# A change to a kernel

A Trainium2 kernel in Tile for eight cores. Each change is traced through the code before it is run; then its result is given, and at the end why.

## The reference

~~~python
import jax, jax.numpy as jnp
from jax import lax
import numpy as np
D_MODEL = 2048
BATCH = 1
SEQ = 256
DEPTH = 1
GLA_HEADS = 4
GLA_KEY_DIM = D_MODEL // 2
GLA_VALUE_DIM = D_MODEL
GLA_HEAD_K = GLA_KEY_DIM // GLA_HEADS
GLA_HEAD_V = GLA_VALUE_DIM // GLA_HEADS
GK_RANK = 16
GATE_LOGIT_NORMALIZER = 16.0
CHUNK = 64
CONV_WIDTH = D_MODEL
CONV_K = 3
FFN_HIDDEN = ((8 * D_MODEL + 3 * 256 - 1) // (3 * 256)) * 256
EPS = 1e-6
IN_SPLITS = [
    GLA_KEY_DIM,
    GLA_KEY_DIM,
    GLA_VALUE_DIM,
    GLA_VALUE_DIM,
    GK_RANK,
    CONV_WIDTH,
    CONV_WIDTH,
    CONV_WIDTH,
    D_MODEL,
    D_MODEL,
]
IN_COLS = int(sum(IN_SPLITS))
SPLIT_IDX = [int(i) for i in np.cumsum(IN_SPLITS)[:-1]]
kernel_name = "hybrid_gla_shortconv_gated_merge"
def rmsnorm(x, w):
    xf = x.astype(jnp.float32)
    y = xf * lax.rsqrt(jnp.mean(xf * xf, axis=-1, keepdims=True) + EPS)
    return (y * w.astype(jnp.float32)).astype(x.dtype)
def gla_chunked(q, k, v, log_g):
    b_, s, h, dk = q.shape
    dv = v.shape[-1]
    n = s // CHUNK
    f32 = jnp.float32
    def chunks(t):
        return t.astype(f32).reshape(b_, n, CHUNK, h, t.shape[-1]).transpose(1, 0, 3, 2, 4)
    qc = chunks(q) * (dk ** -0.5)
    kc = chunks(k)
    vc = chunks(v)
    gc = chunks(log_g)
    bcum = jnp.cumsum(gc, axis=3)
    b_last = bcum[..., -1:, :]
    q_dec = qc * jnp.exp(bcum)
    k_dec = kc * jnp.exp(-bcum)
    k_to_end = kc * jnp.exp(b_last - bcum)
    causal = jnp.tril(jnp.ones((CHUNK, CHUNK), dtype=bool))
    scores = jnp.einsum('nbhik,nbhjk->nbhij', q_dec, k_dec)
    scores = jnp.where(causal, scores, 0.0)
    o_intra = jnp.einsum('nbhij,nbhjv->nbhiv', scores, vc)
    def step(state, inp):
        q_d, k_e, v_n, decay = inp
        o_inter = jnp.einsum('bhik,bhkv->bhiv', q_d, state)
        state = state * decay[:, :, 0, :, None] + jnp.einsum('bhjk,bhjv->bhkv', k_e, v_n)
        return state, o_inter
    state0 = jnp.zeros((b_, h, dk, dv), f32)
    _, o_inter = lax.scan(step, state0, (q_dec, k_to_end, vc, jnp.exp(b_last)))
    o = o_intra + o_inter
    return o.transpose(1, 0, 3, 2, 4).reshape(b_, s, h, dv)
def causal_depthwise_conv(u, w):
    s = u.shape[1]
    up = jnp.pad(u, ((0, 0), (CONV_K - 1, 0), (0, 0)))
    return sum(up[:, j:j + s, :] * w[j] for j in range(CONV_K))
def hybrid_mixer(h, w_in, w_gk_up, b_gk_up, gla_norm_w, conv_w, w_out):
    b_, s, _ = h.shape
    proj = jnp.einsum('bsd,de->bse', h, w_in)
    (q, k, v, g_out, gk_low, gate_b, gate_c, xc, merge_a, merge_b) = jnp.split(proj, SPLIT_IDX, axis=-1)
    gk = jnp.einsum('bsr,rk->bsk', gk_low, w_gk_up) + b_gk_up
    log_g = jax.nn.log_sigmoid(gk.astype(jnp.float32)) / GATE_LOGIT_NORMALIZER
    o = gla_chunked(q.reshape(b_, s, GLA_HEADS, GLA_HEAD_K),
                    k.reshape(b_, s, GLA_HEADS, GLA_HEAD_K),
                    v.reshape(b_, s, GLA_HEADS, GLA_HEAD_V),
                    log_g.reshape(b_, s, GLA_HEADS, GLA_HEAD_K))
    o = rmsnorm(o, gla_norm_w).astype(h.dtype)
    y_a = (o * jax.nn.silu(g_out.reshape(b_, s, GLA_HEADS, GLA_HEAD_V))).reshape(b_, s, GLA_VALUE_DIM)
    y_b = gate_b * causal_depthwise_conv(gate_c * xc, conv_w)
    merged = jax.nn.sigmoid(merge_a) * y_a + jax.nn.sigmoid(merge_b) * y_b
    return jnp.einsum('bse,ed->bsd', merged, w_out)
def swiglu(h, w_gate_up, w_down):
    gu = jnp.einsum('bsd,df->bsf', h, w_gate_up)
    gate, up = jnp.split(gu, [FFN_HIDDEN], axis=-1)
    return jnp.einsum('bsf,fd->bsd', jax.nn.silu(gate) * up, w_down)
def setup_float32(seed: int = 0) -> dict:
    key = jax.random.key(0)
    ks = jax.random.split(key, 12)
    f32 = jnp.float32
    nrm = lambda k, shape, scale: jax.random.normal(k, shape, f32) * scale
    return {
        "x": nrm(ks[0], (BATCH, SEQ, D_MODEL), 1.0),
        "mix_norm_w": 1.0 + nrm(ks[1], (DEPTH, D_MODEL), 0.02),
        "w_in": nrm(ks[2], (DEPTH, D_MODEL, IN_COLS), D_MODEL ** -0.5),
        "w_gk_up": nrm(ks[3], (DEPTH, GK_RANK, GLA_KEY_DIM), GK_RANK ** -0.5),
        "b_gk_up": nrm(ks[4], (DEPTH, GLA_KEY_DIM), 0.1),
        "gla_norm_w": 1.0 + nrm(ks[5], (DEPTH, GLA_HEAD_V), 0.02),
        "conv_w": nrm(ks[6], (DEPTH, CONV_K, CONV_WIDTH), CONV_K ** -0.5),
        "w_out": nrm(ks[7], (DEPTH, D_MODEL, D_MODEL), D_MODEL ** -0.5),
        "ffn_norm_w": 1.0 + nrm(ks[8], (DEPTH, D_MODEL), 0.02),
        "w_gate_up": nrm(ks[9], (DEPTH, D_MODEL, 2 * FFN_HIDDEN), D_MODEL ** -0.5),
        "w_down": nrm(ks[10], (DEPTH, FFN_HIDDEN, D_MODEL), FFN_HIDDEN ** -0.5),
        "final_norm_w": 1.0 + nrm(ks[11], (D_MODEL,), 0.02),
    }
def reference_float32(x, mix_norm_w, w_in, w_gk_up, b_gk_up, gla_norm_w, conv_w, w_out,
              ffn_norm_w, w_gate_up, w_down, final_norm_w):
    h = x
    for l in range(DEPTH):
        h = h + hybrid_mixer(rmsnorm(h, mix_norm_w[l]), w_in[l], w_gk_up[l], b_gk_up[l],
                             gla_norm_w[l], conv_w[l], w_out[l])
        h = h + swiglu(rmsnorm(h, ffn_norm_w[l]), w_gate_up[l], w_down[l])
    return rmsnorm(h, final_norm_w)
_drawn_inputs = setup_float32
def setup_float32(seed=0):
    import zlib
    import numpy as np
    out = dict(_drawn_inputs(seed))
    spreads = {}
    factors = {'b_gk_up': 4.433, 'gla_norm_w': 8.0, 'ffn_norm_w': 4.424, 'final_norm_w': 2.909}
    for name, (base, spread) in spreads.items():
        noise = np.random.default_rng([zlib.crc32(name.encode()), seed]).standard_normal(out[name].shape)
        drawn = base * np.exp(spread * noise) if base else spread * noise
        out[name] = __import__('jax').numpy.asarray(drawn.astype(out[name].dtype))
    for name, factor in factors.items():
        out[name] = (out[name] * factor).astype(out[name].dtype)
    return out
def setup_inputs():
    return {k: jnp.asarray(v).astype(jnp.bfloat16) for k, v in setup_float32(0).items()}
def reference(**inputs):
    out = reference_float32(**{k: v.astype(jnp.float32) for k, v in inputs.items()})
    return jax.tree.map(lambda v: v.astype(jnp.bfloat16), out)
~~~

## The kernel

This version passes the check below. Lines that stand in the diff are not repeated here, as marked.

~~~python
import numpy as np
import concourse.bass as bass
from concourse import mybir
from concourse.masks import make_identity
BF = mybir.dt.bfloat16
F32 = mybir.dt.float32
AF = mybir.ActivationFunctionType
ALU = mybir.AluOpType
ET = mybir.EngineType
EPS = 1e-6
ALL8 = ("core_a", "core_b", "hbm")
def input_shard_spec():
    return {
        "b_gk_up": (None, ("core_a", "core_b")),
        "w_gk_up": (None, None, ("core_a", "core_b")),
        "conv_w": (None, None, ALL8),
        "ffn_norm_w": (None, ALL8),
        "gla_norm_w": (None, "hbm"),
        "final_norm_w": (ALL8,),
        "w_out": (None, None, ALL8),
        "w_down": (None, None, ALL8),
    }
def kernel(tc, ins, outs):
    nc = tc.nc
    out = outs[0]
    x, w_in, w_gu = ins["x"], ins["w_in"], ins["w_gate_up"]
    RG = [list(range(8))]
    mm, act, dve, pool_e, sp = nc.tensor.matmul, nc.scalar.activation, nc.vector, nc.gpsimd, nc.sync
    SYNC = mybir.DependencyInfo(mybir.DependencyClass.Sync, mybir.DependencyReason.DATA)
    sb_cm = tc.sbuf_pool(name="sb", bufs=1)
    ps_cm = tc.psum_pool(name="ps", bufs=1)
    with sb_cm as sb, ps_cm as ps:
        def T(shape, dt, name, tag=None):
            return sb.tile(shape, dt, name=name, tag=tag or name)
        def acc(shape, dt=F32, name="acc"):
            return ps.tile(shape, dt, name=name, tag="acc", bufs=5)
        def sm(shape, dt=F32, name="sm"):
            return ps.tile(shape, dt, name=name, tag="sm", bufs=3)
        scr = T([128, 8, 2, 256], BF, "scr")
        ssr = T([8, 2, 256], BF, "ssr")
        mr0 = T([128, 8, 2, 128], BF, "mr0")
        mr1 = [T([128, 8, 128], BF, f"mr1{b}") for b in range(2)]
# ... lines 43 to 49 stand in the diff
                tc.manual_schedule(engines={ET.PE, ET.Activation, ET.DVE, ET.SP, ET.Pool}):
            sems = list(cc.sems)
            def bcast(dst, src, pat):
                s = sems.pop(0)
# ... lines 54 to 76 stand in the diff
                tiles = []
                for i in range(2):
                    tl = T([128, 8, n], BF, f"{name}{i}")
                    wload(tl[:], kview(w_in, i * 8, (i + 1) * 8, bass.ds(pid * n + col0, n)))
                    tiles.append(tl)
                return lambda k, a=0, b=n: tiles[k // 8][:, k % 8, a:b]
            def group1(name, col0, n):
                tl = T([128, 16, n], BF, name)
# ... lines 85 to 94 stand in the diff
            Wgb = group("wgb", 6160, 256)
            Wma = group1("wma", 12304, 256)
            Wg = group1("wg", 4096, 256)
            wo = [T([128, 8, 256], BF, f"wo{i}", tag=f"wv{i}") for i in range(2)]
# ... lines 99 to 105 stand in the diff
                for s in range(8):
# ... lines 107 to 118 stand in the diff
                    wload(gu1[i][:, :, s_ * 384:s_ * 384 + 320], kview(w_gu, i * 8, i * 8 + 8, bass.ds(pid * 704 + s_ * 5632 + 384, 320)))
            wd = [T([128 if c < 5 else 64, 8, 256], BF, f"wd{c}", tag=["wqk0", "wqk1", "wmb0", "wmb1", "wgb0", "wgb1"][c]) for c in range(6)]
            wdv = ins["w_down"][0, :, :].rearrange("(r f) n -> f r n", r=8)
            for c in range(6):
                n = 128 if c < 5 else 64
                wload(wd[c][:], wdv[c * 128:c * 128 + n, :, :])
            fnw = ins["final_norm_w"]
            wfb = T([128, 256], BF, "wfb")
            wload(wfb[:], fnw[None, :].broadcast(0, 128) if hasattr(fnw[None, :], "broadcast") else fnw[None, :].to_broadcast([128, 256]))
            ident = T([128, 128], BF, "ident")
            make_identity(nc, ident[:])
            epsb = T([128, 1], F32, "epsb")
            pool_e.memset(epsb[:], EPS)
            crow2 = T([12, 128], BF, "crow2")
            wgk = T([16, 256], BF, "wgk")
            ones = T([128, 128], BF, "ones")
            pool_e.memset(ones[:], 1.0)
            pool_e.dma_start(out=wgk[:], in_=ins["w_gk_up"][0, :, :])
            pool_e.dma_start(out=crow2[0:2, :], in_=ins["b_gk_up"][0, :].rearrange("(k p) -> k p", p=128))
            pool_e.dma_start(out=crow2[2:4, :], in_=ins["gla_norm_w"][0, :].rearrange("(k p) -> k p", p=128))
            pool_e.dma_start(out=crow2[4:10, :], in_=ins["conv_w"][0, :, :].rearrange("j (k p) -> (j k) p", p=128))
            pool_e.dma_start(out=crow2[10:12, :], in_=ins["ffn_norm_w"][0, :].rearrange("(k p) -> k p", p=128))
            zeros = T([128, 256], F32, "zeros")
            pool_e.memset(zeros[:], 0.0)
            cps = sm([128, 16], BF, "cps")
            nc.tensor.transpose(cps[:], crow[:, :], ident[0:16, 0:16])
            cw = T([128, 16], F32, "cw")
            dve.tensor_copy(cw[:], cps[:])
            pm = T([8, 128], BF, "pm")
            xT = [T([128, 8, 256], BF, f"xT{h}") for h in range(2)]
            xTn = [T([128, 8, 256], BF, f"xTn{h}") for h in range(2)]
            ss = [[T([128, 1], F32, f"ss{t}{h}") for h in range(2)] for t in range(2)]
            junk = T([128, 1024], BF, "junk")
            junk2 = T([128, 1024], BF, "junk2")
            rs = [T([128, 1], F32, f"rs{t}") for t in range(2)]
            def rstd_of(dst, tmp, a, n):
                act(tmp, a, AF.Ln, scale=1.0 / n, bias=epsb[:])
                act(dst, tmp, AF.Exp, scale=-0.5)
            for h in range(2):
                for t in range(2):
                    tp = acc([128, 8, 128], BF, "tpx")
                    for k in range(8):
                        nc.tensor.transpose(tp[:, k, :], xs[t][h][:, k * 128:(k + 1) * 128], ident[:])
                    if (t, h) != (0, 1):
                        dve.tensor_tensor(xT[h][:, :, t * 128:(t + 1) * 128], tp[:],
                                          cw[:, h * 8:h * 8 + 8, None].to_broadcast([128, 8, 128]), op=ALU.mult)
                    else:
                        for k in range(8):
                            act(xT[h][:, k, t * 128:(t + 1) * 128], tp[:, k, :], AF.Copy, scale=cw[:, 8 + k:9 + k])
            for h in range(2):
                act(junk[:], xs[0][h][:], AF.Square, accum_out=ss[0][h][:])
                dve.scalar_tensor_tensor(junk2[:], xs[1][h][:], 1.0, xs[1][h][:], op0=ALU.mult, op1=ALU.mult,
                                         accum_out=ss[1][h][:])
            dgh = [T([128, 128], BF, f"dgh{t}") for t in range(2)]
            dgl = [T([128, 128], BF, f"dgl{t}") for t in range(2)]
            for t in range(2):
                tmp = T([128, 1], F32, f"rtmp{t}")
                dve.tensor_tensor(tmp[:], ss[t][0][:], ss[t][1][:], op=ALU.add)
                rstd_of(rs[t][:], tmp[:], tmp[:], 2048)
                dve.tensor_scalar(dgh[t][:], ident[:], rs[t][:], None, op0=ALU.mult)
                dve.scalar_tensor_tensor(dgl[t][:], ident[:], rs[t][:], dgh[t][:], op0=ALU.mult, op1=ALU.subtract)
            def xk(k, a=0, b=256):
# ... lines 181 to 214 stand in the diff
            gklT = T([16, 256], BF, "gklT")
            act(gklT[:], gkp[:], AF.Copy)
            cps2 = sm([128, 12], BF, "cps2")
# ... lines 218 to 233 stand in the diff
            for d in range(2):
                act(za[:, d, :], psgk[:, d, :], AF.Abs, bias=cw2[:, d:d + 1])
                dve.tensor_scalar(zm[:, d, :], psgk[:, d, :], cw2[:, d:d + 1], 0.0, op0=ALU.add, op1=ALU.min)
            act(za[:], za[:], AF.Exp, scale=-1.0)
            act(za[:], za[:], AF.Ln, bias=1.0)
            dve.tensor_tensor(zm[:], zm[:], za[:], op=ALU.subtract)
            for d in range(2):
                dve.tensor_tensor_scan(B[:, d, :], zm[:, d, :], zeros[:], 0.0, op0=ALU.add, op1=ALU.add)
            pM = T([128, 2], F32, "pM")
            dve.tensor_scalar(pM[:], B[:, :, 191], 1.0 / 16, None, op0=ALU.mult)
# ... lines 244 to 249 stand in the diff
            Bf = Bc[:].rearrange("p d c f -> p d (c f)")
            act(ek[:], Bf, AF.Exp, scale=-1.0 / 16)
            act(eq[:], Bf, AF.Exp, scale=1.0 / 16)
# ... lines 253 to 264 stand in the diff
                uu = T([128, 256], F32, f"u{b}")
                dve.tensor_tensor(uu[:], p[:], xc[b][:], op=ALU.mult)
                u.append(uu)
            def conv(b):
                c1 = T([128, 256], F32, f"cv{b}")
                w0, w1, w2 = (cw2[:, 4 + 2 * j + b:5 + 2 * j + b] for j in range(3))
                dve.tensor_scalar(c1[:], u[b][:], w2, None, op0=ALU.mult)
                dve.scalar_tensor_tensor(c1[:, 1:], u[b][:, :255], w1, c1[:, 1:], op0=ALU.mult, op1=ALU.add)
                dve.scalar_tensor_tensor(c1[:, 2:], u[b][:, :254], w0, c1[:, 2:], op0=ALU.mult, op1=ALU.add)
                cv.append(c1)
            qd = T([128, 2, 256], BF, "qd")
            kd = T([128, 2, 256], BF, "kd")
            ke = T([128, 2, 128], BF, "ke")
            kr = scr[:, bass.ds(hk, 1), :, :].rearrange("p a b f -> p (a b) f")
            qr = scr[:, bass.ds(hd, 1), :, :].rearrange("p a b f -> p (a b) f")
            dve.tensor_tensor(kd[:], kr, ek[:], op=ALU.mult)
            dve.scalar_tensor_tensor(qd[:], qr, 1.0 / 16, eq[:], op0=ALU.mult, op1=ALU.mult)
            dve.tensor_tensor(ke[:], kr[:, :, 0:128], ee[:], op=ALU.mult)
            tmb = []
            def mb_mm(b):
                p = colmm(Wmb, b * 128, name="pmb")
                tt = T([128, 256], F32, f"tmb{b}", tag=["x01", "x10"][b])
                act(tt[:], p[:], AF.Copy)
                tmb.append(tt)
            mb_mm(0)
            psc = sm([128, 384], F32, "psc")
            for j, (kt, ks, qs) in enumerate(((kd, 0, 0), (kd, 128, 128), (ke, 0, 128))):
                for d in range(2):
                    mm(psc[:, j * 128:(j + 1) * 128], lhsT=kt[:, d, ks:ks + 128], rhs=qd[:, d, qs:qs + 128],
                       start=(d == 0), stop=(d == 1))
            S = T([128, 384], BF, "S")
            dve.tensor_copy(S[:], psc[:])
            S2 = T([128, 2, 128], BF, "S2")
            pool_e.affine_select(S2[:], S[:, 0:256].rearrange("p (a f) -> p a f", a=2), pattern=[[0, 2], [1, 128]],
                                 compare_op=ALU.is_ge, fill=0.0, base=0, channel_multiplier=-1)
            conv(0)
            conv(1)
            mb_mm(1)
            pso = sm([128, 2, 256], F32, "pso")
            for b in range(2):
                bs = slice(b * 128, b * 128 + 128)
                mm(pso[:, b, 0:128], lhsT=vt[0][:, bs], rhs=S2[:, 0, :], start=True, stop=True)
                mm(pso[:, b, 128:256], lhsT=vt[0][:, bs], rhs=S[:, 256:384], start=True, stop=False)
                mm(pso[:, b, 128:256], lhsT=vt[1][:, bs], rhs=S2[:, 1, :], start=False, stop=True)
            sqo = T([128, 2, 256], BF, "sqo", tag="qk")
            act(sqo[:], pso[:], AF.Square)
            osb = T([128, 2, 256], F32, "osb", tag="junk")
# ... lines 312 to 322 stand in the diff
                    sss = T([1, 2, 256], BF, "sss")
# ... lines 324 to 329 stand in the diff
                prs = sm([128, 256], F32, "prs")
                for a in range(2):
                    mm(prs[:], lhsT=pm[:], rhs=ssr[:, a, :], start=(a == 0), stop=(a == 1))
                ro = T([128, 256], F32, "ro", tag="rb")
                rstd_of(ro[:], ro[:], prs[:], 512)
                nc.scalar.preload_act_table_set("silu_and_others")
                for b in range(2):
                    act(tmb[b][:], tmb[b][:], AF.Tanh, scale=0.5)
                for b in range(2):
                    y = T([128, 256], F32, f"ya{b}", tag=f"xc{b}")
                    dve.scalar_tensor_tensor(y[:], osb[:, b, :], cw2[:, 2 + b:3 + b], ro[:], op0=ALU.mult, op1=ALU.mult)
                    ya.append(y)
            mg0 = T([128, 2, 128], BF, "mg0")
            mg1 = [T([128, 128], BF, f"mg1{b}") for b in range(2)]
            def ma_act(b, t, p):
                ta = T([128, 128], F32, f"ta{b}{t}", tag=f"ta{b}")
                act(ta[:], p[:], AF.Tanh, scale=0.5)
                return ta
            def g_mm(b, t):
                p = colmm(Wg, b * 128, t0=t * 128, t1=t * 128 + 128, name="pg")
                sg = T([128, 128], F32, f"sg{b}{t}", tag=f"sg{b}")
                act(sg[:], p[:], AF.Silu)
                return sg
            def merge(b, t, ta, sg, dst):
# ... lines 354 to 368 stand in the diff
                sg = g_mm(b, 1)
                merge(b, 1, ta, sg, mg1[b][:])
                bcast(mr1[b][:], mg1[b][:], "R p f -> S p R f")
            nc.scalar.preload_act_table_set("natural_log_exp_and_others")
            pxo = sm([128, 2, 256], BF, "pxo")
            for t in range(2):
                for b in range(2):
                    nc.tensor.transpose(pxo[:, b, t * 128:(t + 1) * 128], xo[:, t, b * 128:(b + 1) * 128], ident[:])
            xoT = T([128, 2, 256], F32, "xoT", tag="junk2")
            dve.tensor_copy(xoT[:], pxo[:])
            xwT = T([128, 2, 256], F32, "xwT", tag="za")
            wf5 = T([128, 2], F32, "wf5")
            dve.tensor_scalar(wf5[:], cw2[:, 10:12], 0.5, None, op0=ALU.mult)
            for b in range(2):
                dve.tensor_scalar(xwT[:, b, :], xoT[:, b, :], cw2[:, 10 + b:11 + b], None, op0=ALU.mult)
            hs = [T([128, 2, 128], BF, f"hs{t}") for t in range(2)]
            h1 = [T([128, 2, 128], F32, f"h1{t}", tag=["qd", "kd"][t]) for t in range(2)]
            ab = [T([128, 2, 128], BF, f"ab{t}") for t in range(2)]
            hsq = [T([128, 2, 128], BF, f"hsq{t}") for t in range(2)]
            def wout_mm(p, t, db, bs, first, last):
                n = 0
                for b in bs:
                    for r in range(8):
                        rhs = mr0[:, r, b, :] if t == 0 else mr1[b][:, r, :]
                        mm(p[:], lhsT=wo[r // 4][:, (r * 2 + b) % 8, db * 128:db * 128 + 128], rhs=rhs,
                           start=(first and n == 0), stop=(last and n == 8 * len(bs) - 1))
# ... lines 395 to 401 stand in the diff
                bcast(hr[:, t], hs[t][:], "R p b f -> S p R b f")
                act(hsq[t][:], h1[t][:], AF.Square)
            ph = [acc([128, 128], F32, f"ph{b}") for b in range(2)]
            for db in range(2):
                wout_mm(ph[db], 0, db, (0, 1), True, True)
                wout_evac(0, db, ph[db])
            wout_post(0)
            ph1 = [acc([128, 128], F32, f"ph{b}") for b in range(2)]
            for db in range(2):
                wout_mm(ph1[db], 1, db, (0,), True, False)
            for db in range(2):
                wout_mm(ph1[db], 1, db, (1,), False, True)
                wout_evac(1, db, ph1[db])
            wout_post(1)
            hss = [T([1, 2, 128], BF, f"hss{t}") for t in range(2)]
            def hsum(t):
                p = sm([1, 128], F32, "phs")
                for b in range(2):
                    mm(p[:], lhsT=ones[:, 0:1], rhs=hsq[t][:, b, :], start=(b == 0), stop=(b == 1))
                act(hss[t][:, 0, :], p[:], AF.Copy)
                dve.tensor_tensor(hss[t][:, 1, :], p[:], hss[t][:, 0, :], op=ALU.subtract)
                bcast(hsr[t][:].rearrange("r a f -> r (a f)"), hss[t][:].rearrange("r a f -> r (a f)"), "R p f -> S (R p) f")
            hsum(0)
            hsum(1)
            h1n = [T([128, 256], F32, f"h1n{t}", tag=f"u{t}") for t in range(2)]
            rhx = T([128, 2, 129], F32, "rhx")
            rt = [rhx[:, t, 128:129] for t in range(2)]
            def hnat(t):
                p = sm([128, 256], BF, "phn")
                for db in range(2):
                    nc.tensor.transpose(p[:, db * 128:(db + 1) * 128], ab[t][:, db, :], ident[:])
                dve.tensor_tensor(h1n[t][:], p[:], xo[:, t, :], op=ALU.add)
            def hrstd(t):
                p = sm([128, 132], F32, "prh")
                for a in range(2):
                    mm(p[:, 0:128], lhsT=ones[0:8, :], rhs=hsr[t][:, a, :], start=(a == 0), stop=(a == 1))
                for a in range(2):
                    mm(p[:, 128:129], lhsT=hsr[t][:, a, :], rhs=ones[0:8, 0:1], start=(a == 0), stop=(a == 1))
                rstd_of(rhx[:, t, :], rhx[:, t, :], p[:, 0:129], 2048)
                if t == 1:
                    nc.scalar.preload_act_table_set("silu_and_others")
            def gw(c, k):
                return gp0[k // 8][:, k % 8, c * 128:c * 128 + 128] if c < 3 else gu1[k // 8][:, k % 8, (c - 3) * 128:(c - 2) * 128]
            def uw(c, k):
                return up0[k // 8][:, k % 8, c * 128:c * 128 + 128] if c < 3 else gu1[k // 8][:, k % 8, 384 + (c - 3) * 128:384 + (c - 2) * 128]
            def gu_mm(p, wf, sl):
                for k in range(16):
                    if sl is None:
                        mm(p[:], lhsT=wf(k), rhs=hr[:, :, k // 2, k % 2, :], start=(k == 0), stop=(k == 15))
                    else:
                        mm(p[:, sl * 128:(sl + 1) * 128], lhsT=wf(k), rhs=hr[:, sl, k // 2, k % 2, :],
                           start=(k == 0), stop=(k == 15))
            aT = [T([128 if c < 5 else 64, 256], BF, f"aT{c}", tag=f"aT{c % 3}") for c in range(6)]
            def glu(c, pg, pu):
                n = 128 if c < 5 else 64
                gt = T([128, 256], F32, f"gt{c}", tag=["eq", "ek"][c % 2])
                dve.tensor_tensor(gt[:n, :].rearrange("p (t f) -> p t f", t=2), pg.rearrange("p (t f) -> p t f", t=2),
                                  rhx[:n, :, 0:128], op=ALU.mult)
                act(gt[:n, :], gt[:n, :], AF.Silu)
                dve.tensor_tensor(aT[c][:], gt[:n, :], pu, op=ALU.mult)
                bcast(ar[c][:], aT[c][:], "R p f -> S p R f")
            pgs = [acc([128, 256], F32, "pgg") for c in range(3)]
            for c in range(3):
                gu_mm(pgs[c], lambda k: gw(c, k), 0)
            hrstd(0)
            hnat(0)
            for c in range(3):
                gu_mm(pgs[c], lambda k: gw(c, k), 1)
            hrstd(1)
            hnat(1)
            for c in range(3):
                pu = acc([128, 256], F32, "puu")
                gu_mm(pu, lambda k: uw(c, k), None)
                glu(c, pgs[c][:], pu[:])
            for i in range(2):
                pool_e.tensor_copy(gu1[i][:, :, 320:384], gu1[i][:, :, 640:704])
            for c in range(3, 5):
                pg = acc([128, 256], F32, "pgg")
                pu = acc([128, 256], F32, "puu")
                gu_mm(pg, lambda k: gw(c, k), None)
                gu_mm(pu, lambda k: uw(c, k), None)
                glu(c, pg[:], pu[:])
            pm5 = acc([128, 256], F32, "pm5")
# ... lines 485 to 518 stand in the diff
~~~

## The check

Each version is built for the chip and then run in the instruction-level simulator with its race detector on. The run must end, and the outputs must be finite and agree with the reference within bounds. A version can fail by a data race, a semaphore race, a deadlock, NaN or inf, wrong values, a read of memory that it has not written, or a refusal by the build. The simulator fills memory that was never written with NaN and refuses most reads of bytes that still belong to an earlier tile. Tile gives a tile its slot at its first write; tiles of one tag take their slots in the order in which the code first writes them, while other ready work may be reordered; a deadlock over slots is found when the kernel is built.

## Change 1, to the kernel above

~~~diff
--- before.py
+++ after.py
@@ -43,7 +43,7 @@
         hr = T([128, 2, 8, 2, 128], BF, "hr")
         hsr = [T([8, 2, 128], BF, f"hsr{t}") for t in range(2)]
         ar = [T([128 if c < 5 else 64, 8, 256], BF, f"ar{c}") for c in range(6)]
-        fr = [T([128, 8, 260], BF, f"fr{t}") for t in range(2)]
+        fr = [T([128, 8, 258], BF, f"fr{t}") for t in range(2)]
         shared = [scr, ssr, mr0, *mr1, hr, *hsr, *ar, *fr]
         NS = 18
         with tc.collective(replica_groups=RG, shared_outs=[s[:] for s in shared], sems=NS) as cc, \
@@ -54,23 +54,30 @@
                 inc = cc.remote_dma_broadcast_einops(dst, src, remote_sem=s, repeat=pat)
                 cc.wait_inc(s, inc, acquire=[dst])
             xs = [[T([128, 1024], BF, f"x{t}{h}") for h in range(2)] for t in range(2)]
+            crow = T([16, 128], BF, "crow")
+            nc.scalar.dma_start(out=crow[:], in_=ins["mix_norm_w"][0, :].rearrange("(k p) -> k p", p=128))
             for h in range(2):
                 for t in range(2):
-                    nc.scalar.dma_start(out=xs[t][h][:], in_=x[0, t * 128:(t + 1) * 128, h * 1024:(h + 1) * 1024])
+                    (sp if h == 0 else nc.scalar).dma_start(out=xs[t][h][:], in_=x[0, t * 128:(t + 1) * 128, h * 1024:(h + 1) * 1024])
             nc.scalar.preload_act_table_set("natural_log_exp_and_others")
-            crow = T([16, 128], BF, "crow")
-            sp.dma_start(out=crow[:], in_=ins["mix_norm_w"][0, :].rearrange("(k p) -> k p", p=128))
             pid = sp.partition_id()
             vpid = dve.partition_id()
             hd = dve.snap(vpid // 2)
             hk = dve.snap(vpid // 2 + 4)
             chain = []
-            def wload(dst, src, depth=3):
+            def wload(dst, src, depth=3, paced=True):
                 d = sp.dma_start(out=dst, in_=src)
-                if len(chain) >= depth:
-                    tc.add_manual_dep(d.ins, chain[-depth], SYNC, reason="pace")
-                chain.append(d.ins.name)
-                return d
+                if paced:
+                    if len(chain) >= depth:
+                        tc.add_manual_dep(d.ins, chain[-depth], SYNC, reason="pace")
+                    chain.append(d.ins.name)
+                return d.ins
+            held = {}
+            def hold(key, ins_):
+                held.setdefault(key, []).append(ins_)
+            def release(key, after):
+                for i_ in held.pop(key, []):
+                    tc.add_manual_dep(i_, after.ins.name, SYNC, reason="hold")
             def kview(w, k0, k1, col):
                 return w[0, k0 * 128:k1 * 128, col].rearrange("(p k) n -> p k n" if False else "(k p) n -> p k n", p=128)
             def group(name, col0, n):
@@ -85,10 +92,15 @@
                 for i in range(2):
                     wload(tl[:, i * 8:i * 8 + 8, :], kview(w_in, i * 8, (i + 1) * 8, bass.ds(pid * n + col0, n)))
                 return lambda k, a=0, b=n: tl[:, k, a:b]
-            wgkl = T([128, 16, 16], BF, "wgkl")
-            Wv = group("wv", 2048, 256)
-            wload(wgkl[:], kview(w_in, 0, 16, slice(6144, 6160)))
-            Wqk = group("wqk", 0, 256)
+            wqk = [T([128, 8, 256], BF, f"wqk{i}") for i in range(2)]
+            for i in range(4):
+                wload(wqk[i // 2][:, (i % 2) * 4:(i % 2) * 4 + 4, :], kview(w_in, i * 4, i * 4 + 4, bass.ds(pid * 256, 256)))
+            def Wqk(k, a, b):
+                return wqk[k // 8][:, k % 8, a:b]
+            wv = [T([128, 8, 272], BF, f"wv{i}") for i in range(2)]
+            for i in range(2):
+                wload(wv[i][:, :, 256:272], kview(w_in, i * 8, i * 8 + 8, slice(6144, 6160)), paced=False)
+                wload(wv[i][:, :, 0:256], kview(w_in, i * 8, i * 8 + 8, bass.ds(pid * 256 + 2048, 256)))
             Wxc = group("wxc", 10256, 256)
             Wgc = group("wgc", 8208, 256)
             Wmb = group("wmb", 14352, 256)
@@ -99,7 +111,7 @@
             for i in range(2):
                 wload(wo[i][:], kview(ins["w_out"], i * 8, i * 8 + 8, slice(0, 256)))
             xo = T([128, 2, 256], BF, "xo")
-            wload(xo[:], x[0, :, bass.ds(pid * 256, 256)].rearrange("(t p) n -> p t n", p=128))
+            wload(xo[:], x[0, :, bass.ds(pid * 256, 256)].rearrange("(t p) n -> p t n", p=128), paced=False)
             pmf = T([8, 128], F32, "pmf")
             pm_np = np.zeros((8, 8, 128), np.float32)
             for r in range(8):
@@ -107,12 +119,18 @@
                     if r // 2 == s // 2:
                         pm_np[r, s, :] = 1.0
             pm_d = nc.inline_tensor(pm_np)
-            wload(pmf[:], pm_d[bass.ds(pid, 1), :, :].rearrange("a s n -> (a s) n"))
+            wload(pmf[:], pm_d[bass.ds(pid, 1), :, :].rearrange("a s n -> (a s) n"), paced=False)
             gp0 = [T([128, 8, 384], BF, f"gp0{i}", tag=f"wxc{i}") for i in range(2)]
             up0 = [T([128, 8, 384], BF, f"up0{i}", tag=f"wgc{i}") for i in range(2)]
-            for base, tl in ((0, gp0), (5632, up0)):
-                for i in range(2):
-                    wload(tl[i][:], kview(w_gu, i * 8, i * 8 + 8, bass.ds(pid * 704 + base, 384)))
+            for i in range(2):
+                d = wload(gp0[i][:], kview(w_gu, i * 8, i * 8 + 8, bass.ds(pid * 704, 384)))
+                if i == 1:
+                    hold("mr0", d)
+            for i in range(4):
+                d = wload(up0[i // 2][:, (i % 2) * 4:(i % 2) * 4 + 4, :],
+                          kview(w_gu, i * 4, i * 4 + 4, bass.ds(pid * 704 + 5632, 384)))
+                if i < 2:
+                    hold(f"hr{i}", d)
             gu1 = [T([128, 8, 704], BF, f"gu1{i}", tag=["wma", "wg"][i]) for i in range(2)]
             for s_ in range(2):
                 for i in range(2):
@@ -181,34 +199,50 @@
                 return xTn[k // 8][:, k % 8, a:b]
             def xr(k, a=0, b=256):
                 return xT[k // 8][:, k % 8, a:b]
-            psv = [acc([128, 256], F32, f"psv{t}") for t in range(2)]
-            for h in range(2):
-                for t in range(2):
-                    for k in range(h * 8, h * 8 + 8):
-                        mm(psv[t][:], lhsT=xr(k, t * 128, t * 128 + 128), rhs=Wv(k), start=(k == 0), stop=(k == 15))
-            psg = sm([128, 2, 16], F32, "psg")
-            for t in range(2):
-                for k in range(16):
-                    mm(psg[:, t, :], lhsT=xr(k, t * 128, t * 128 + 128), rhs=wgkl[:, k, :], start=(k == 0), stop=(k == 15))
-            vt = []
-            gkl = T([128, 2, 16], BF, "gkl")
-            for t in range(2):
-                v = T([128, 256], BF, f"v{t}")
-                act(v[:], psv[t][:], AF.Copy, scale=rs[t][:])
-                vt.append(v)
-                dve.tensor_scalar(gkl[:, t, :], psg[:, t, :], rs[t][:], None, op0=ALU.mult)
             def colmm(W, a, n=128, t0=0, t1=256, name="pc", xf=None, evac=None):
                 p = acc([128, t1 - t0], F32, name)
                 for k in range(16):
                     mm(p[:n, :], lhsT=W(k, a, a + n), rhs=(xf or xk)(k, t0, t1), start=(k == 0), stop=(k == 15))
                 return p
+            pqk = [acc([128, 256], F32, f"pqk{b}") for b in range(2)]
+            for i in range(4):
+                for b in range(2):
+                    for k in range(i * 4, i * 4 + 4):
+                        mm(pqk[b][:], lhsT=Wqk(k, b * 128, b * 128 + 128), rhs=xr(k), start=(k == 0), stop=(k == 15))
+            psv = [acc([128, 272], F32, f"psv{t}") for t in range(2)]
+            for h in range(2):
+                for t in range(2):
+                    for k in range(h * 8, h * 8 + 8):
+                        mm(psv[t][:], lhsT=xr(k, t * 128, t * 128 + 128), rhs=wv[h][:, k % 8, :], start=(k == 0), stop=(k == 15))
             rbp = sm([128, 256], F32, "rbp")
             for t in range(2):
                 mm(rbp[:, t * 128:(t + 1) * 128], lhsT=ones[:], rhs=dgh[t][:], start=True, stop=False)
                 mm(rbp[:, t * 128:(t + 1) * 128], lhsT=ones[:], rhs=dgl[t][:], start=False, stop=True)
             rb = T([128, 256], F32, "rb")
             act(rb[:], rbp[:], AF.Copy)
+            qk = T([128, 2, 256], BF, "qk")
+            for b in range(2):
+                dve.tensor_tensor(qk[:, b, :], pqk[b][:], rb[:], op=ALU.mult)
+            bcast(scr[:], qk[:], "R p b f -> S p R b f")
             pool_e.tensor_tensor(xTn[1][:], xT[1][:], rb[:, None, :].to_broadcast([128, 8, 256]), op=ALU.mult)
+            gkl = T([128, 2, 16], BF, "gkl")
+            vt = []
+            for t in range(2):
+                act(gkl[:, t, :], psv[t][:, 256:272], AF.Copy, scale=rs[t][:])
+            for t in range(2):
+                v = T([128, 256], BF, f"v{t}")
+                act(v[:], psv[t][:, 0:256], AF.Copy, scale=rs[t][:])
+                vt.append(v)
+            dve.tensor_tensor(xTn[0][:], xT[0][:], rb[:, None, :].to_broadcast([128, 8, 256]), op=ALU.mult)
+            xc = []
+            def xc_mm(b):
+                p = colmm(Wxc, b * 128, name="pxc", xf=xr)
+                tt = T([128, 256], F32, f"xc{b}")
+                dve.tensor_tensor(tt[:], p[:], rb[:], op=ALU.mult)
+                xc.append(tt)
+            pxc0 = acc([128, 256], F32, "pxc")
+            for k in range(8):
+                mm(pxc0[:], lhsT=Wxc(k, 0, 128), rhs=xr(k), start=(k == 0), stop=False)
             gkp = sm([16, 256], BF, "gkp")
             for t in range(2):
                 nc.tensor.transpose(gkp[:, t * 128:(t + 1) * 128], gkl[:, t, :], ident[:])
@@ -218,16 +252,11 @@
             nc.tensor.transpose(cps2[:], crow2[:, :], ident[0:12, 0:12])
             cw2 = T([128, 12], F32, "cw2")
             act(cw2[:], cps2[:], AF.Copy)
-            dve.tensor_tensor(xTn[0][:], xT[0][:], rb[:, None, :].to_broadcast([128, 8, 256]), op=ALU.mult)
-            qk = T([128, 2, 256], BF, "qk")
-            for b in range(2):
-                p = colmm(Wqk, b * 128, name="pqk", xf=xr)
-                dve.tensor_tensor(qk[:, b, :], p[:], rb[:], op=ALU.mult)
-                if b == 0:
-                    psgk = sm([128, 2, 256], F32, "psgk")
-                    for d in range(2):
-                        mm(psgk[:, d, :], lhsT=wgk[:, d * 128:(d + 1) * 128], rhs=gklT[:], start=True, stop=True)
-            bcast(scr[:], qk[:], "R p b f -> S p R b f")
+            for k in range(8, 16):
+                mm(pxc0[:], lhsT=Wxc(k, 0, 128), rhs=xr(k), start=False, stop=(k == 15))
+            psgk = sm([128, 2, 256], F32, "psgk")
+            for d in range(2):
+                mm(psgk[:, d, :], lhsT=wgk[:, d * 128:(d + 1) * 128], rhs=gklT[:], start=True, stop=True)
             za = T([128, 2, 256], F32, "za")
             zm = T([128, 2, 256], F32, "zm")
             B = T([128, 2, 256], F32, "B")
@@ -244,6 +273,10 @@
             Bc = T([128, 2, 2, 128], F32, "Bc", tag="zm")
             Bv = B[:].rearrange("p d (c f) -> p d c f", c=2)
             dve.tensor_tensor(Bc[:], Bv, Bv[:, :, :, 63:64].to_broadcast([128, 2, 2, 128]), op=ALU.subtract)
+            tt = T([128, 256], F32, "xc0")
+            dve.tensor_tensor(tt[:], pxc0[:], rb[:], op=ALU.mult)
+            xc.append(tt)
+            xc_mm(1)
             eq = T([128, 2, 256], F32, "eq")
             ek = T([128, 2, 256], F32, "ek")
             ee = T([128, 2, 128], F32, "ee")
@@ -253,12 +286,6 @@
             for d in range(2):
                 act(ee[:, d, :], B[:, d, 0:128], AF.Exp, scale=-1.0 / 16, bias=pM[:, d:d + 1])
             u = []
-            xc = []
-            for b in range(2):
-                p = colmm(Wxc, b * 128, name="pxc", xf=xr)
-                tt = T([128, 256], F32, f"xc{b}")
-                dve.tensor_tensor(tt[:], p[:], rb[:], op=ALU.mult)
-                xc.append(tt)
             cv = []
             for b in range(2):
                 p = colmm(Wgc, b * 128, name="pgc")
@@ -312,11 +339,11 @@
             act(osb[:], pso[:], AF.Copy)
             yb = []
             for b in range(2):
-                p = colmm(Wgb, b * 128, name="pgb")
-                y = T([128, 256], F32, f"yb{b}", tag=["x11", "x00"][b])
-                dve.tensor_tensor(y[:], p[:], cv[b][:], op=ALU.mult)
-                yb.append(y)
-                if b == 0:
+                p = acc([128, 256], F32, "pgb")
+                for k in range(16):
+                    mm(p[:], lhsT=Wgb(k, b * 128, b * 128 + 128), rhs=xk(k), start=(k == 0), stop=(k == 15))
+                    if b or k != 10:
+                        continue
                     pss = sm([1, 256], F32, "pss")
                     for bb in range(2):
                         mm(pss[:], lhsT=ones[:, 0:1], rhs=sqo[:, bb, :], start=(bb == 0), stop=(bb == 1))
@@ -324,6 +351,9 @@
                     act(sss[:, 0, :], pss[:], AF.Copy)
                     dve.tensor_tensor(sss[:, 1, :], pss[:], sss[:, 0, :], op=ALU.subtract)
                     bcast(ssr[:].rearrange("r a f -> r (a f)"), sss[:].rearrange("r a f -> r (a f)"), "R p f -> S (R p) f")
+                y = T([128, 256], F32, f"yb{b}", tag=["x11", "x00"][b])
+                dve.tensor_tensor(y[:], p[:], cv[b][:], op=ALU.mult)
+                yb.append(y)
             dve.tensor_copy(pm[:], pmf[:])
             ya = []
             def gla_norm():
@@ -354,15 +384,17 @@
                 tsl = slice(t * 128, t * 128 + 128)
                 dve.scalar_tensor_tensor(ta[:], ta[:], 1.0, ya[b][:, tsl], op0=ALU.add, op1=ALU.mult)
                 dve.tensor_tensor(ta[:], ta[:], sg[:], op=ALU.mult)
-                dve.tensor_tensor(dst, ta[:], yb[b][:, tsl], op=ALU.add)
-            pma = [colmm(Wma, b * 128, t0=0, t1=128, name="pma") for b in range(2)]
+                return dve.tensor_tensor(dst, ta[:], yb[b][:, tsl], op=ALU.add)
+            pma = [colmm(Wma, 0, t0=0, t1=128, name="pma")]
             gla_norm()
+            pma.append(colmm(Wma, 128, t0=0, t1=128, name="pma"))
             tas = [ma_act(b, 0, pma[b]) for b in range(2)]
             for b in range(2):
                 dve.scalar_tensor_tensor(yb[b][:], tmb[b][:], 1.0, yb[b][:], op0=ALU.add, op1=ALU.mult)
             for b in range(2):
                 sg = g_mm(b, 0)
-                merge(b, 0, tas[b], sg, mg0[:, b, :])
+                last = merge(b, 0, tas[b], sg, mg0[:, b, :])
+            release("mr0", last)
             bcast(mr0[:], mg0[:], "R p b f -> S p R b f")
             for b in range(2):
                 ta = ma_act(b, 1, colmm(Wma, b * 128, t0=128, t1=256, name="pma"))
@@ -395,7 +427,9 @@
                         n += 1
             def wout_evac(t, db, p):
                 tsl = slice(t * 128, t * 128 + 128)
-                dve.scalar_tensor_tensor(hs[t][:, db, :], p[:], wf5[:, db:db + 1], xwT[:, db, tsl], op0=ALU.mult, op1=ALU.add)
+                d = dve.scalar_tensor_tensor(hs[t][:, db, :], p[:], wf5[:, db:db + 1], xwT[:, db, tsl], op0=ALU.mult, op1=ALU.add)
+                if db == 1:
+                    release(f"hr{t}", d)
                 act(ab[t][:, db, :], p[:], AF.Copy, scale=0.5)
                 dve.scalar_tensor_tensor(h1[t][:, db, :], p[:], 0.5, xoT[:, db, tsl], op0=ALU.mult, op1=ALU.add)
             def wout_post(t):
@@ -485,34 +519,40 @@
             gu_mm(pm5, lambda k: gu1[k // 8][:, k % 8, 256:384], None)
             glu(5, pm5[0:64, :], pm5[64:128, :])
             nc.scalar.preload_act_table_set("natural_log_exp_and_others")
-            for t in range(2):
-                p = acc([128, 256], F32, f"pd{t}")
+            NF = 258
+            def down_mm(t, n0, n1, name):
+                p = acc([128, n1 - n0], F32, name)
                 for c in range(6):
                     for r in range(8):
-                        mm(p[:], lhsT=ar[c][:, r, t * 128:(t + 1) * 128], rhs=wd[c][:, r, :],
+                        mm(p[:], lhsT=ar[c][:, r, t * 128:(t + 1) * 128], rhs=wd[c][:, r, n0:n1],
                            start=(c == 0 and r == 0), stop=(c == 5 and r == 7))
-                h2 = T([128, 256], F32, f"h2{t}", tag=f"cv{t}")
-                dve.scalar_tensor_tensor(h2[:], p[:], rt[t], h1n[t][:], op0=ALU.mult, op1=ALU.add)
-                fs = T([128, 260], BF, f"fs{t}")
-                s2 = T([128, 1], F32, f"s2{t}")
-                j3 = T([128, 256], BF, f"j3{t}", tag=["S", "S2"][t])
-                act(j3[:], h2[:], AF.Square, accum_out=s2[:])
-                dve.tensor_tensor(fs[:, 0:256], h2[:], wfb[:], op=ALU.mult)
-                dve.tensor_copy(fs[:, 256:257], s2[:])
-                dve.tensor_tensor(fs[:, 257:258], s2[:], fs[:, 256:257], op=ALU.subtract)
-                dve.memset(fs[:, 258:260], 0.0)
-                bcast(fr[t][:], fs[:], "R p f -> S p R f")
-            for t in range(2):
-                fsum = T([128, 1], F32, f"fsum{t}")
-                dve.tensor_reduce(fsum[:], fr[t][:, :, 256:258], axis=mybir.AxisListType.XY, op=ALU.add)
+                return p
+            h2 = [T([128, 256], F32, f"h2{t}", tag=f"cv{t}") for t in range(2)]
+            fs = [T([128, NF], BF, f"fs{t}") for t in range(2)]
+            s2 = [T([128, 1], F32, f"s2{t}") for t in range(2)]
+            def down_evac(t, p, n0, n1):
+                j3 = T([128, 256], BF, f"j3{t}{n0}", tag=["S", "S2"][t])
+                dve.scalar_tensor_tensor(h2[t][:, n0:n1], p[:], rt[t], h1n[t][:, n0:n1], op0=ALU.mult, op1=ALU.add)
+                act(j3[:, n0:n1], h2[t][:, n0:n1], AF.Square, accum_out=s2[t][:])
+                dve.tensor_tensor(fs[t][:, n0:n1], h2[t][:, n0:n1], wfb[:, n0:n1], op=ALU.mult)
+                dve.tensor_copy(fs[t][:, 256:257], s2[t][:])
+                dve.tensor_tensor(fs[t][:, 257:258], s2[t][:], fs[t][:, 256:257], op=ALU.subtract)
+            def final(t, fsum, src):
                 rf = T([128, 1], F32, f"rf{t}")
                 rstd_of(rf[:], fsum[:], fsum[:], 2048)
-                ots = [T([128, 4, 256], BF, f"ot{t}{h}", tag=["junk", "junk2"][h]) for h in range(2)]
-                for hf in range(2):
-                    rsl = slice(hf * 4, hf * 4 + 4)
-                    if hf == 0:
-                        dve.tensor_scalar(ots[hf][:], fr[t][:, rsl, 0:256], rf[:], None, op0=ALU.mult)
-                    else:
-                        act(ots[hf][:], fr[t][:, rsl, 0:256], AF.Copy, scale=rf[:])
-                    sp.dma_start(out=out[0, t * 128:(t + 1) * 128, hf * 1024:(hf + 1) * 1024],
-                                 in_=ots[hf][:].rearrange("p r f -> p (r f)"))
+                ot = T([128, 8, 256], BF, f"ot{t}", tag=["wma", "wg"][t])
+                dve.tensor_scalar(ot[:, 0:4, :], src(0, 4), rf[:], None, op0=ALU.mult)
+                sp.dma_start(out=out[0, t * 128:(t + 1) * 128, 0:1024], in_=ot[:, 0:4, :].rearrange("p r f -> p (r f)"))
+                dve.tensor_scalar(ot[:, 4:8, :], src(4, 8), rf[:], None, op0=ALU.mult)
+                nc.scalar.dma_start(out=out[0, t * 128:(t + 1) * 128, 1024:2048], in_=ot[:, 4:8, :].rearrange("p r f -> p (r f)"))
+            p0 = down_mm(0, 0, 256, "pd0")
+            down_evac(0, p0, 0, 256)
+            bcast(fr[0][:], fs[0][:], "R p f -> S p R f")
+            p1 = down_mm(1, 0, 256, "pd1")
+            fsum = [T([128, 1], F32, f"fsum{t}") for t in range(2)]
+            dve.tensor_reduce(fsum[0][:], fr[0][:, :, 256:258], axis=mybir.AxisListType.XY, op=ALU.add)
+            final(0, fsum[0], lambda a, b: fr[0][:, a:b, 0:256])
+            down_evac(1, p1, 0, 256)
+            bcast(fr[1][:], fs[1][:], "R p f -> S p R f")
+            dve.tensor_reduce(fsum[1][:], fr[1][:, :, 256:258], axis=mybir.AxisListType.XY, op=ALU.add)
+            final(1, fsum[1], lambda a, b: fr[1][:, a:b, 0:256])
~~~

### Trace

1. The diff, hunk by hunk.
 - `fr` shrinks from 260 to 258 columns per rank, still one of the `shared` tiles.
 - `crow` moves to the ACT DMA queue and the h == 0 halves of `xs` to SP. `wload` gains `paced` and returns `d.ins`. `hold`/`release` are new.
 - `wgkl`, `Wv` and the old `Wqk` go. `wqk[i]` loads in four parts, and `wv[i]` is [128, 8, 272] with the gate columns at 256:272.
 - `xo` and `pmf` become unpaced.
 - `gp0[1]` and the first two of four `up0` pieces are held.
 - `pqk`, `psv`, `qk`, the `scr` broadcast, `gkl`, `vt`, `xTn` and `pxc0` are reordered.
 - `pss` moves inside the `pgb` loop at k == 10. `merge` returns its last instruction. One `pma` moves behind `gla_norm()`.
 - `wout_evac` releases `hr0` and `hr1`.
 - The tail is rewritten: `h2`, `fs`, `s2` become lists, and `ot` uses tags `wma`/`wg`.

2. The widths in the tail. `NF = 258`, and `fs[t]` is [128, 258]. `down_evac` writes 0:256, 256:257 and 257:258, so all 258 columns exist before `bcast(fr[t][:], fs[t][:], ...)`. The removed `dve.memset(fs[:, 258:260], 0.0)` covered columns that no longer exist. The reduce reads 256:258 of eight ranks and `src` reads 0:256. A row is 516 bytes, a multiple of the 2-byte element size, which is the alignment the Trainium skill's SBUF page asks for. No byte is read unwritten.

3. Loads at the start. `crow` is written by `nc.scalar.dma_start` before the `cps` transpose reads it. All four `xs` tiles are still written once: h = 0 from SP, h = 1 from ACT. Two queues give no mutual order, but the four destinations are distinct and Tile tracks each reader.

4. The new projection weights. For i = 0..3, `wqk[i // 2][:, (i % 2) * 4:...+4, :]` takes k rows i*4..i*4+3: i = 0 fills wqk0 0:4, i = 3 fills wqk1 4:8. `Wqk(k)` reads `wqk[k // 8][:, k % 8]`, matching. `wv[i]` takes columns 6144:6160 into 256:272 and `pid * 256 + 2048` into 0:256; both pieces cover all 272 columns. The `wv0`/`wv1` slots are now sized by 272 columns, and `wo` of 256 fits. Growth is 2·8·16·2 = 512 bytes per partition against 512 freed by `wgkl`, so no space sum is needed.

5. The `pqk` and `psv` groups. Does interleaving two open groups clear one another's bits? `pqk[0]` and `pqk[1]` are separate `acc` tiles, each padded to its own bank. For i = 0, b = 0, k = 0 has `start`; i = 3, k = 15 has `stop`. Between them only the other bank is touched. `psv[t]` is 272 fp32 = 1088 bytes, within 2 KiB; k = 0 starts and k = 15 stops. The separate banks close it.

6. Slots of `acc` (5) and `sm` (3). First writes: four `tpx`, then pqk0, pqk1, psv0, psv1, pxc0. The four `tpx` are released by the `xT` evacuations, which precede every reader of `xT`. `pxc0` is the fifth live tile. It stays open across the `gkp` and `cps2` transposes, which lie in `sm`. The next `acc` writer is `xc_mm(1)`; by then pqk0 and pqk1 have been read by the `qk` products, issued earlier on DVE and needing only `rb`. `sm` order is cps, rbp, gkp, cps2, psgk: cps is freed by `cw`, rbp by the ACT copy to `rb`. psgk waits on those already finished copies. No cycle.

7. In-order engines around the gate. PE: pxc0 first half, gkp, cps2, pxc0 second half, psgk. gkp needs `gkl`, written by ACT from `psv[t][:, 256:272]` with `rs[t]`; psgk needs `gklT`, an ACT copy of gkp. ACT order is rb, gkl, v, gklT, cw2, each with PE inputs earlier than its own consumers. DVE order is qk, xTn[0], the zm work, Bc, then the xc0 product, which needs pxc0 finished; PE finishes it before psgk, which zm already awaited. `xc` is defined before its appends and holds xc0, xc1 in order for `xc[b]`. Closed.

8. Can the new forward dependencies close a cycle? `release("mr0", last)` makes the SP load of `gp0[1]` wait for the last DVE op of `merge(1, 0)`. SP is in order, so every later SP DMA waits too. What does that merge need from SP? The h == 0 halves of `xs`, wqk, wv, Wxc, Wgc, Wmb, Wgb, Wma, Wg, pmf: all issued ahead of `gp0[1]`. `crow2` and `wgk` come on the Pool queue. Nothing behind it is needed.

9. Next, `hr0` and `hr1`. `up0` pieces i = 0 and i = 1 wait for `wout_evac(0, 1)` and `wout_evac(1, 1)`. These need `wo`, `xo` (for `xwT`, `xoT`), `mr0` and `mr1`. `wo` and `xo` precede `gp0` on SP. Everything behind the held pieces (the rest of `up0`, `gu1`, `wd`, `wfb`) is first read after both evacuations. The keys match: "hr0" with t = 0, "hr1" with t = 1, at `db == 1`. Pacing edges point backwards in SP order.

10. Could the broadcasts sit on SP behind the held loads? The issuing engine is inside `remote_dma_broadcast_einops`, not printed. In the passing version `gu1`, a later tenant of tag `wma`, is loaded on SP, and must wait for `Wma` readers that PE runs after the `prs` matmul on `ssr`. A broadcast of `ssr` queued behind that load could not have completed, so broadcasts do not queue behind these loads. That reading closes the cycle.

11. Whether the builder accepts an edge to an instruction traced later is not printed either. The edge is by name, across engines, and acyclic by steps 8 and 9, so an order that respects it exists.

12. The `pss` move. For b = 0, `if b or k != 10: continue` reaches the block once, at k = 10. PE there reads `sqo`, an ACT Square of `pso` issued earlier. `pss` is in `sm`, and the open `p` in `acc`. The `ssr` broadcast stays between `scr` and `mr0` in the semaphore pop order. `y` is written after the whole k loop. Closed.

13. `pma` and `gla_norm`. `pma[1]` is appended before `tas` uses it, and `ya` is filled before `merge`. `gla_norm` waits for a remote `ssr`, which each core sends earlier from its own `sss`. No core waits before sending.

14. The tail's reuse. `ot` takes tag `wma`/`wg` after `gu1`: last `gu1` readers are the `pm5` matmuls, and `ot` is written after `fr[0]` has arrived, long after them. `ot` is 4096 bytes in a slot of 11264. DVE runs evac 0, reduce 0, final 0, evac 1. Reduce 0 waits for peers' `fr[0]`, which each peer sends before its own reduce 0. ACT issues its output DMA after the DVE write that feeds it, and its later Square needs only `p1` and DVE progress. `out` quarters are disjoint: 0:1024 from SP, 1024:2048 from ACT.

15. Values. `gkl` on ACT is the same product as on DVE. The second half of the output moves from ACT to DVE with the same scale. `s2` and its bf16 remainder are unchanged.

16. Weighing: no fault follows. The riskiest new access is the SP load held on a later DVE instruction. It closes because `wload(wo[i][:], ...)`, `xo` and `pmf` all precede `gp0[1]` on SP. What remains is the builder's handling of the forward edge. The forecast is a pass.

Verdict before the run: it passes the check (chance of passing: 77 in 100).

### Result

The version passed the check.

## Why change 1 passed

A near version produced NaN or inf:

~~~text
concourse.bass_interp.WorkerFailure: Worker process crashed during simulation: 4 (exit code 1), 6 (exit code 1), 7 (exit code 1)
Worker 4 raised bass_rust.NonfiniteError: fs0_1251 has 1 nan elements, 0.0030281007751937986%
(The other workers' errors are in this exception's `raised`, and on stderr.)
~~~

From that version to this one:

~~~diff
--- before.py
+++ after.py
@@ -530,9 +530,12 @@
             h2 = [T([128, 256], F32, f"h2{t}", tag=f"cv{t}") for t in range(2)]
             fs = [T([128, NF], BF, f"fs{t}") for t in range(2)]
-            def down_evac(t, p, n0, n1, s2):
+            s2 = [T([128, 1], F32, f"s2{t}") for t in range(2)]
+            def down_evac(t, p, n0, n1):
                 j3 = T([128, 256], BF, f"j3{t}{n0}", tag=["S", "S2"][t])
                 dve.scalar_tensor_tensor(h2[t][:, n0:n1], p[:], rt[t], h1n[t][:, n0:n1], op0=ALU.mult, op1=ALU.add)
-                act(j3[:, n0:n1], h2[t][:, n0:n1], AF.Square, accum_out=s2)
+                act(j3[:, n0:n1], h2[t][:, n0:n1], AF.Square, accum_out=s2[t][:])
                 dve.tensor_tensor(fs[t][:, n0:n1], h2[t][:, n0:n1], wfb[:, n0:n1], op=ALU.mult)
+                dve.tensor_copy(fs[t][:, 256:257], s2[t][:])
+                dve.tensor_tensor(fs[t][:, 257:258], s2[t][:], fs[t][:, 256:257], op=ALU.subtract)
             def final(t, fsum, src):
                 rf = T([128, 1], F32, f"rf{t}")
@@ -544,12 +547,12 @@
                 nc.scalar.dma_start(out=out[0, t * 128:(t + 1) * 128, 1024:2048], in_=ot[:, 4:8, :].rearrange("p r f -> p (r f)"))
             p0 = down_mm(0, 0, 256, "pd0")
-            down_evac(0, p0, 0, 256, fs[0][:, 256:258].bitcast(F32))
+            down_evac(0, p0, 0, 256)
             bcast(fr[0][:], fs[0][:], "R p f -> S p R f")
             p1 = down_mm(1, 0, 256, "pd1")
             fsum = [T([128, 1], F32, f"fsum{t}") for t in range(2)]
-            dve.tensor_reduce(fsum[0][:], fr[0][:, :, 256:258].bitcast(F32), axis=mybir.AxisListType.XY, op=ALU.add)
+            dve.tensor_reduce(fsum[0][:], fr[0][:, :, 256:258], axis=mybir.AxisListType.XY, op=ALU.add)
             final(0, fsum[0], lambda a, b: fr[0][:, a:b, 0:256])
-            down_evac(1, p1, 0, 256, fs[1][:, 256:258].bitcast(F32))
+            down_evac(1, p1, 0, 256)
             bcast(fr[1][:], fs[1][:], "R p f -> S p R f")
-            dve.tensor_reduce(fsum[1][:], fr[1][:, :, 256:258].bitcast(F32), axis=mybir.AxisListType.XY, op=ALU.add)
+            dve.tensor_reduce(fsum[1][:], fr[1][:, :, 256:258], axis=mybir.AxisListType.XY, op=ALU.add)
             final(1, fsum[1], lambda a, b: fr[1][:, a:b, 0:256])
~~~

The change narrows `fr` and `fs` to 258 columns. The last two carry this core's part of the row's sum of squares to the peers. They hold ordinary bf16 values: `dve.tensor_copy(fs[t][:, 256:257], s2[t][:])` rounds the fp32 sum, and `dve.tensor_tensor(fs[t][:, 257:258], s2[t][:], fs[t][:, 256:257], op=ALU.subtract)` stores the remainder. Both are finite, and the reduce over 256:258 reads them as bf16 and adds them into the fp32 `fsum`.

The near version instead wrote the fp32 sum through `fs[0][:, 256:258].bitcast(F32)`, leaving raw halves in a bf16 tile. The low half is arbitrary mantissa bits; read as bf16, it is a NaN when its exponent bits are all ones and its mantissa bits are not zero. The message fits: `fs0_1251 has 1 nan elements, 0.0030281007751937986%` is one element in 128 x 258 = 33024, and it names only workers 4, 6 and 7, which fits data-dependent bits, though the errors of 6 and 7 are not printed. The message names no column, but columns 0:256 and the fp32 sum are computed alike in the version that passed, and the high half of a finite fp32 sum of this size is a finite bf16 number, so the low half is left. The deciding rule: values are checked for finiteness in the dtype of the view through which an instruction or a DMA reads them. The broadcast reads `fs[0][:]` with no bitcast, so as bf16, and the element count in the message fits that. Whether the near version would be sound on a chip is not run.

The trace in hindsight. The forecast was right. Step 2 (every column written) and step 15 ("`s2` and its bf16 remainder are unchanged") close the tail that the near version broke, though neither asks how the bits read as bf16; step 16 ranked the held SP load as riskiest instead.

Step 13 is false in "No core waits before sending": `sss` comes from `sqo`, `pso`, `S`, `qd` and `qr`, and `qr` reads `scr`, which peers fill. The acyclic reason is that `scr` is sent from local `qk`. Step 1 is also wrong in "`wqk[i]` loads in four parts": the four loads fill both tiles, two for each, as step 4 has it.

Steps 10 and 11 rested on code that is not printed, the broadcast's issuing engine and the builder's handling of forward edges. The pass settles for this check that the held loads build and end.

To carry over. When a change packs an fp32 value into a bf16 tile that is sent to peers through a bf16 view, check that each half is a finite bf16 number; a rounded value plus its remainder is, a bitcast need not be.
